# A change to a kernel

A Trainium2 kernel in Tile. Each change is traced through the code before it is run; then its result is given, and at the end why.

## The inputs

From the reference program:

~~~python
D_MODEL = 1024
BATCH = 1
SEQ = 256
DEPTH = 2
DEC_BATCH = 8
DEC_SEQ = 8
PAST_LEN = 1024
PAGE_SIZE = 128
SSM_GROUP = 16
SSM_GROUPS = D_MODEL // SSM_GROUP
SSM_STATE = 64
DT_MIN = 1e-3
DT_MAX = 1e-1
MLA_HEADS = 8
QK_NOPE = 128
QK_ROPE = 64
V_HEAD = 128
KV_LORA = 256
Q_LORA = 384
ROPE_BASE = 10000.0
Q_BLOCK = 128
MLA_SCALE = (QK_NOPE + QK_ROPE) ** -0.5
MEM_TOKENS = 256
MEM_HEADS = 4
MEM_HEAD_DIM = D_MODEL // MEM_HEADS
MEM_SCALE = MEM_HEAD_DIM ** -0.5
D_FF = 4 * D_MODEL
EPS = 1e-6
kernel_name = 'yoco_s5_mla_memory_decoder_step'
~~~

The reference program's inputs, by name, type and shape:

~~~text
x_prompt: float32 [1, 256, 1024]
x_sample: float32 [8, 8, 1024]
cache_ssm_re: float32 [1, 8, 64, 64]
cache_ssm_im: float32 [1, 8, 64, 64]
cache_kv_latent: float32 [80, 128, 256]
cache_k_rope: float32 [80, 128, 64]
cache_mem_k: float32 [2, 8, 256, 4, 256]
cache_mem_v: float32 [2, 8, 256, 4, 256]
page_table: int32 [8, 8]
mem_prompt: float32 [1, 256, 1024]
norm_mix_pre: float32 [2, 1024]
norm_mix_post: float32 [2, 1024]
norm_mem_pre: float32 [2, 1024]
norm_mem_post: float32 [2, 1024]
norm_mlp_pre: float32 [2, 1024]
norm_mlp_post: float32 [2, 1024]
mem_in_norm: float32 [2, 1024]
w_mem_q: float32 [2, 1024, 1024]
w_mem_k: float32 [2, 1024, 1024]
w_mem_v: float32 [2, 1024, 1024]
w_mem_o: float32 [2, 1024, 1024]
w_mlp_up: float32 [2, 1024, 4096]
w_mlp_down: float32 [2, 4096, 1024]
ssm_a_re: float32 [1, 64, 64]
ssm_a_im: float32 [1, 64, 64]
ssm_log_dt: float32 [1, 64]
ssm_b_re: float32 [1, 64, 64, 16]
ssm_b_im: float32 [1, 64, 64, 16]
ssm_c_re: float32 [1, 64, 16, 64]
ssm_c_im: float32 [1, 64, 16, 64]
ssm_d: float32 [1, 1024]
w_glu: float32 [1, 1024, 2048]
kv_in_norm: float32 [1024]
w_dkv: float32 [1024, 256]
kv_latent_norm: float32 [256]
w_kr: float32 [1024, 64]
w_uk: float32 [256, 8, 128]
w_uv: float32 [256, 8, 128]
w_dq: float32 [1, 1024, 384]
q_norm: float32 [1, 384]
w_uq: float32 [1, 384, 8, 192]
w_o: float32 [1, 1024, 1024]
~~~

## The kernel

This version passes the check below. Parts that the changes do not touch are left out, as marked.

~~~python
from contextlib import ExitStack
import numpy as np
import concourse.bass as bass
import concourse.bacc as bacc
import concourse.tile as tile
from concourse import mybir
from concourse.bass_utils import run_bass_kernel_spmd
F32 = mybir.dt.float32
F32R = mybir.dt.float32r
I32 = mybir.dt.int32
AF = mybir.ActivationFunctionType
ALU = mybir.AluOpType
AX = mybir.AxisListType
PSUM = bass.MemoryType.PSUM
D = 1024
KD = D // 128
SEQ = 256
DB = 8
DS = 8
NT = SEQ + DB * DS
NS = DB * DS
PAST = 1024
PAGE = 128
NPG = PAST // PAGE
G, N, K = 64, 64, 16
L = DS
NC_P = SEQ // L
NCH = NC_P + DB
# ... lines 29 to 32 left out
MT = 256
MH = 4
FF = 4096
# ... lines 36 to 70 left out
def sub_ap(ap, offset, dims):
    return bass.AP(tensor=ap.tensor, offset=ap.offset + offset, ap=[list(ap.ap[0])] + [list(d) for d in dims])
class Trunk:
    def __init__(self, tc, I, O):
        self.tc, self.nc, self.I, self.O = tc, tc.nc, I, O
        self.mark = lambda name: None
# ... lines 77 to 80 left out
    def transpose(self, out, in_):
        b = in_.base_partition() if hasattr(in_, 'base_partition') else 0
        k = in_.shape[0]
        self.nc.tensor.transpose(out, in_, self.ident[b:b + k, b:b + k])
# ... lines 85 to 101 left out
        ps = self.ps_tp.tile([128, 512], F32, name="ss", tag="tp")
# ... lines 103 to 106 left out
    def rsqrt(self, ss, dim, extra=None, tag="r"):
        nc = self.nc
        n = ss.shape[1]
        rt = self.sm.tile([128, n], F32, name="rt", tag="rt" + tag, bufs=1)
        if extra is None:
            nc.scalar.activation(rt, ss, AF.Sqrt, bias=self.eps, scale=1.0 / dim)
        else:
            v = self.sm.tile([128, n], F32, name="rv", tag="rt" + tag, bufs=1)
            nc.vector.scalar_tensor_tensor(v, ss, 1.0 / dim, extra, op0=ALU.mult, op1=ALU.add)
            rt = self.sm.tile([128, n], F32, name="rt2", tag="rw", bufs=1)
# ... lines 117 to 122 left out
        raw = self.wp.tile([128, 1024], F32, name="wraw", bufs=self.WB[0])
        for shaper, src in srcs:
            nc.sync.dma_start(shaper(raw), src)
        hi = self.wp.tile([128, 1024], F32R, name="whi", bufs=self.WB[1])
# ... lines 127 to 131 left out
        nc.tensor.matmul(ps, wh, xh, start=start, stop=False)
        nc.tensor.matmul(ps, wh, xl, start=False, stop=False)
        nc.tensor.matmul(ps, wl, xh, start=False, stop=stop)
    def dense(self, W, KT, nb, xh, xl, evac, Gs, n=NT, pairs=None):
        Wv = W.rearrange("(k p) c -> p k c", p=128)
        b0 = 0
        gi = 0
        while b0 < nb:
# ... lines 140 to 143 left out
            for k0 in range(0, KT, kc):
# ... lines 145 to 148 left out
                else:
                    hw = w // 2
                    c0 = b0 // 2 * 128
# ... lines 152 to 162 left out
    def update(self, y, r, gpost, pres, stat=True):
        nc, h = self.nc, self.h
        st = self.stat_new()
        for j in range(KD):
# ... lines 167 to 169 left out
            for g, hi, lo in pres:
                nc.scalar.activation(hi[:, j, :], h[:, j, :], AF.Copy, scale=g(j))
                nc.vector.scalar_tensor_tensor(lo[:, j, :], h[:, j, :], g(j), hi[:, j, :].bitcast(F32),
                                               op0=ALU.mult, op1=ALU.subtract)
            if stat:
                self.stat_add(st, h[:, j, :])
        return st
    def gain(self, name, layer):
        base = (GAINS.index(name) * 2 + layer) * KD
        return lambda j: self.gT[:, base + j:base + j + 1]
    def xbuf(self):
        xh = self.xp.tile([128, KD, NT], F32R, name="xh")
        xl = self.xp.tile([128, KD, NT], F32R, name="xl")
        return xh, xl
    def build(self):
        tc, nc, I, O = self.tc, self.nc, self.I, self.O
        with ExitStack() as ctx:
            pool = lambda name, bufs=1, **k: ctx.enter_context(tc.tile_pool(name=name, bufs=bufs, **k))
            self.cp = pool("const")
            self.hp = pool("resid")
            self.sm = pool("small")
            self.wp = pool("weights")
            self.xp = pool("x")
# ... lines 193 to 199 stand in the diff
            self.ones = cp.tile([128, 128], F32, name="ones")
            nc.vector.memset(self.ones, 1.0)
            self.eps = cp.tile([128, 1], F32, name="eps")
# ... lines 203 to 210 left out
            ps = self.ps_tp.tile([128, 512], F32, name="gps", tag="tp")
            self.transpose(ps[:, :125], gn)
            nc.vector.tensor_copy(self.gT[:, :125], ps[:, :125])
            self.h = self.hp.tile([128, KD, NT], F32, name="h")
# ... lines 215 to 228 stand in the diff
    def load_x(self):
        nc, I, h = self.nc, self.I, self.h
        xt = []
        for i in range(3):
            t = self.wp.tile([128, 1024], F32, name="wraw", bufs=self.WB[0])
# ... lines 234 to 237 left out
            xt.append(t)
        st = self.stat_new()
        for j in range(KD):
            ps = self.ps_tp.tile([128, 512], F32, name="xps", tag="tp")
# ... lines 242 to 244 left out
            nc.vector.tensor_copy(h[:, j, :], ps[:, :NT])
            self.stat_add(st, h[:, j, :])
        self.r_x, _ = self.rsqrt(self.stat_sum(st), D)
    def store_y(self):
        nc, O, h = self.nc, self.O, self.h
        for i in range(3):
            n = 128 if i < 2 else NS
            t = self.wp.tile([128, 1024], F32, name="wraw", bufs=self.WB[0])
            for q in range(2):
                ps = self.ps_tp.tile([128, 512], F32, name="yps", tag="tp")
# ... lines 255 to 258 left out
                else:
                    nc.scalar.activation(t[:n, q * 512:(q + 1) * 512], ps[:n, :], AF.Copy)
            if i < 2:
                nc.sync.dma_start(O[0][0, i * 128:(i + 1) * 128, :], t)
            else:
                nc.sync.dma_start(O[1].rearrange("b t d -> (b t) d"), t[:NS])
    def mem_prepare(self, mp, g, xh, xl):
        nc, I = self.nc, self.I
        mt = []
        for i in range(2):
            t = self.wp.tile([128, 1024], F32, name="wraw", bufs=self.WB[0])
            nc.sync.dma_start(t, I['mem_prompt'][0, i * 128:(i + 1) * 128, :])
            mt.append(t)
        st = self.stat_new(MT)
        for j in range(KD):
            ps = self.ps_tp.tile([128, 512], F32, name="mps", tag="tp")
            for i in range(2):
                self.transpose(ps[:, i * 128:(i + 1) * 128], mt[i][:, j * 128:(j + 1) * 128])
            m = ps[:, :MT]
            nc.scalar.activation(xh[:, j, :MT], m, AF.Copy, scale=g(j))
            nc.vector.scalar_tensor_tensor(xl[:, j, :MT], m, g(j), xh[:, j, :MT].bitcast(F32),
                                           op0=ALU.mult, op1=ALU.subtract)
            self.stat_add(st, m)
        self.r_mem = mp.tile([128, MT], F32, name="r_mem")
        rt = mp.tile([128, MT], F32, name="rt_mem")
        nc.scalar.activation(rt, self.stat_sum(st), AF.Sqrt, bias=self.eps, scale=1.0 / D)
        nc.vector.reciprocal(self.r_mem, rt)
        self.r_memc = mp.tile([128, 2], F32, name="r_memc")
        ps = self.ps_tp.tile([128, 512], F32, name="mps2", tag="tp")
        for i in range(2):
            self.transpose(ps[:, i:i + 1], self.r_mem[0:1, i * 128:(i + 1) * 128])
        nc.vector.tensor_copy(self.r_memc, ps[:, 0:2])
    def mem_kv(self, l, mp):
        nc, I, O = self.nc, self.I, self.O
        xh, xl = self.xbuf()
# ... lines 294 to 300 stand in the diff
        Wv = I['w_mem_v'][l].rearrange("(k p) c -> p k c", p=128)
        for half in range(2):
            pv = [self.ps_mm.tile([128, 512], F32, name="mm", tag="mm") for _ in range(2)]
            for k0 in range(0, KD, 2):
                hi, lo = self.load_chunk([(lambda t: t.rearrange("p (k c) -> p k c", c=512),
                                           Wv[:, k0:k0 + 2, half * 512:(half + 1) * 512])], 1024)
                for kk in range(2):
                    k = k0 + kk
                    s = slice(kk * 512, (kk + 1) * 512)
# ... lines 310 to 318 stand in the diff
                ps = self.ps_tp.tile([128, 512], F32, name="kps", tag="tp")
                for j in range(4):
# ... lines 321 to 327 stand in the diff
        eng.tensor_sub(outr, t1, t2)
# ... lines 329 to 342 stand in the diff
        with tc.tile_pool(name="ybuf", bufs=1) as yp:
            y = yp.tile([128, KD, NT], F32, name="y")
            st = self.stat_new()
            z1 = {}
            def evac(b, ps):
                grp, o = divmod(b, 4)
                if o < 2:
                    z1[o] = ps
                else:
                    j = grp * 2 + o - 2
                    sg = self.small("t_up", bufs=2)
                    nc.scalar.activation(sg, ps, AF.Sigmoid)
                    nc.vector.tensor_mul(y[:, j, :], z1[o - 2], sg)
                    self.stat_add(st, y[:, j, :])
            self.dense(I['w_glu'][0], KD, 2 * KD, lambda k: xh[:, k, :], lambda k: xl[:, k, :], evac, [4], pairs=D)
            r, _ = self.rsqrt(self.stat_sum(st), D)
            self.x = self.xbuf()
# ... lines 360 to 394 stand in the diff
        V.tensor_mul(w(3), ar, dt)
        A.activation(mag, w(3), AF.Exp)
        V.tensor_mul(ang, ai, dt)
        V.tensor_scalar(w(4), ang, 1.0 / (2 * np.pi), MAGIC, op0=ALU.mult, op1=ALU.add)
        V.tensor_scalar(w(4), w(4), MAGIC, None, op0=ALU.subtract)
        V.scalar_tensor_tensor(w(5), w(4), -C1, ang, op0=ALU.mult, op1=ALU.add)
        V.scalar_tensor_tensor(w(5), w(4), -C2, w(5), op0=ALU.mult, op1=ALU.add)
        V.scalar_tensor_tensor(w(5), w(4), -C3, w(5), op0=ALU.mult, op1=ALU.add)
        V.tensor_scalar(w(5), w(5), PI_IN, -PI_IN, op0=ALU.min, op1=ALU.max)
        A.activation(w(6), w(5), AF.Sin)
# ... lines 405 to 462 stand in the diff
        nc.sync.dma_start(gxn, I['norm_mix_pre'][0].rearrange("(g k) -> g k", k=K))
        V.tensor_copy(gx, gxn[:, None, :].to_broadcast([G, 8, K]))
        ps = tp("gups")
        self.transpose(ps[:, :G], gx.rearrange("g s k -> g (s k)"))
        V.tensor_copy(gU, ps[:, :G])
        dn = sp.tile([4, 4, 4, 32], F32, name="dn")
        V.memset(dn, 0.0)
        for hq in range(4):
            for q in range(4):
                g0 = (q // 2) * 32 + hq * 8 + (q % 2) * 4
                nc.sync.dma_start(dn[:, hq, q, 0:K], I['ssm_d'][0, g0 * K:(g0 + 4) * K].rearrange("(j k) -> j k", k=K))
        ps = tp("dps")
        for hq in range(4):
            self.transpose(ps[:, hq * 4:(hq + 1) * 4], dn[:, hq].rearrange("j q k -> j (q k)"))
        dT = sp.tile([128, 4, 4], F32, name="dT")
        V.tensor_copy(dT, ps[:, :16].rearrange("p (a b) -> p a b", a=4))
        dg = sp.tile([128, K], F32, name="dg")
        V.tensor_add(dg, self.ident[:, 0:K], self.ident[:, 32:32 + K])
        V.tensor_add(dg, dg, self.ident[:, 64:64 + K])
        V.tensor_add(dg, dg, self.ident[:, 96:96 + K])
        ps = tp("rps")
        for t in range(L):
# ... lines 485 to 502 stand in the diff
                for gl in range(8):
                    self.transpose(ps[:, gl * NCH:(gl + 1) * NCH], xr[:, gl].rearrange("p s k -> p (s k)"))
                g0 = hh * 32 + hq * 8
# ... lines 506 to 648 stand in the diff
                for s in range(L):
                    self.transpose(ps[:, s * NCH:(s + 1) * NCH],
                                   yc[hh * 64:hh * 64 + NCH, s].rearrange("c g k -> c (g k)"))
                j = hh * 4 + hq
                gt = self.small("t_up", bufs=2)
# ... lines 654 to 659 stand in the diff
        nc.vector.tensor_reduce(mx, ps, op=ALU.max, axis=AX.X)
        nc.vector.tensor_scalar(mx, mx, -scale, None, op0=ALU.mult)
        e = pool.tile([128, n], F32, name="e", bufs=3)
        s = pool.tile([128, 1], F32, name="s", bufs=4)
        nc.scalar.activation(e, ps, AF.Exp, bias=mx, scale=scale, accum_out=s)
        rs = pool.tile([128, 1], F32, name="rs", bufs=4)
        nc.vector.reciprocal(rs, s)
# ... lines 667 to 673 stand in the diff
        at = lambda name: self.ps_at.tile([128, 512], F32, name=name, tag="at")
        xh, xl = self.x
        r = self.r_next
# ... lines 677 to 682 stand in the diff
                V.tensor_mul(q[:, b, :], ps[:, :SEQ], r[:, :SEQ])
                V.tensor_mul(sub_ap(qm, b * 256, [[128, 2], [40, 4], [1, 8]]),
                             ps[:, SEQ:].rearrange("p (j i t) -> p j i t", j=2, i=4),
                             r[:, SEQ:].rearrange("p (j i t) -> p j i t", j=2, i=4))
            self.dense(I['w_mem_q'][l], KD, KD, lambda k: xh[:, k, :], lambda k: xl[:, k, :], evac, [4, 2])
            oh, ol = self.xbuf()
            self.mark(f'mas{l}')
            for j in range(2):
                sps = at("sps")
                vb = []
                for i in range(4):
                    b = 4 * j + i
                    kn = ap.tile([128, 2, D], F32, name="kn", bufs=2)
                    nc.sync.dma_start(kn, I['cache_mem_k'][l, b].rearrange("(i p) h d -> p i (h d)", p=128))
                    vv = ap.tile([128, 2, D], F32, name="vn", bufs=4)
                    nc.sync.dma_start(vv, I['cache_mem_v'][l, b].rearrange("(i p) h d -> p i (h d)", p=128))
                    vb.append(vv)
                    ktb = ap.tile([128, KD, MT], F32, name="ktb", bufs=2)
                    for b2 in range(4):
# ... lines 702 to 706 left out
                        dst = ktb[:, b2 * 2:b2 * 2 + 2, :].rearrange("p x m -> p (x m)")
# ... lines 708 to 739 left out
                src = ps[:, :256].rearrange("p (d h c) -> p h d c", d=2, h=4)
# ... lines 741 to 744 left out
            self.mark(f'map{l}')
            for h in range(MH):
                pt = ap.tile([128, 2, SEQ], F32, name="ptp", bufs=2)
                for qt in range(2):
                    sps = at("pps")
                    for db in range(2):
                        nc.tensor.matmul(sps[:, :MT], q[:, h * 2 + db, qt * 128:(qt + 1) * 128], kt[:, h * 2 + db, :],
                                         start=db == 0, stop=db == 1)
                    e, _ = self.softmax(ap, sps[:, :MT], MT, MEM_SCALE)
                    ps = tp("ptq")
                    for m in range(2):
                        self.transpose(ps[:, m * 128:(m + 1) * 128], e[:, m * 128:(m + 1) * 128])
                    A.activation(pt[:, :, qt * 128:(qt + 1) * 128], ps[:, :256].rearrange("p (m c) -> p m c", m=2), AF.Copy)
                for db in range(2):
# ... lines 759 to 761 left out
                                         start=m == 0, stop=m == 1)
                    b = h * 2 + db
# ... lines 764 to 770 stand in the diff
        nc = self.nc
        st = self.stat_new()
        def evac(b, ps):
            nc.scalar.activation(y[:, b, :], ps, AF.Copy)
            self.stat_add(st, ps)
        fh = oh if callable(oh) else (lambda k: oh[:, k, :])
        fl = ol if callable(ol) else (lambda k: ol[:, k, :])
        self.dense(W, KT, KD, fh, fl, evac, [2])
        self.mark('upd')
        r, _ = self.rsqrt(self.stat_sum(st), D, extra=extra)
        pres = []
        if pre is not None:
            self.x = self.xbuf()
            pres = [(self.gain(pre, l),) + tuple(self.x)]
        st = self.update(y, r, self.gain(post, l), pres, stat=not last)
        if not last:
            self.r_next, self.rt_next = self.rsqrt(self.stat_sum(st), D)
    def mlp(self, l):
        tc, nc, I = self.tc, self.nc, self.I
        V, A = nc.vector, nc.scalar
        xh, xl = self.x
        with tc.tile_pool(name="mlp", bufs=1) as hp:
# ... lines 793 to 797 left out
            hh = hp.tile([128, FF // 128, NT], F32R, name="hh")
# ... lines 799 to 811 left out
    def mla(self):
        tc, nc, I, O = self.tc, self.nc, self.I, self.O
        V, A = nc.vector, nc.scalar
        tp = lambda name: self.ps_tp.tile([128, 512], F32, name=name, tag="tp")
        at = lambda name: self.ps_at.tile([128, 512], F32, name=name, tag="at")
        h = self.h
        r, rt = self.r_next, self.rt_next
        with ExitStack() as ctx:
            pool = lambda name, bufs=1, **k: ctx.enter_context(tc.tile_pool(name=name, bufs=bufs, **k))
            mp = pool("mla")
# ... lines 822 to 836 left out
            with tc.tile_pool(name="mla1", bufs=1) as m1:
# ... lines 838 to 851 left out
                xh, xl = self.xbuf()
# ... lines 853 to 861 left out
                st = self.stat_new()
# ... lines 863 to 895 left out
                xh, xl = self.xbuf()
# ... lines 897 to 904 left out
                def evac_q(b, ps):
                    gq = self.gT[:, 122 + b:123 + b]
# ... lines 907 to 914 left out
                    t = self.wp.tile([128, 1024], F32, name="wraw", bufs=self.WB[0])
# ... lines 916 to 924 left out
                for hp in range(4):
                    c0 = hp * 384
# ... lines 927 to 953 left out
            with tc.tile_pool(name="mla2", bufs=1) as m2:
# ... lines 955 to 975 left out
                for hp in range(4):
                    for rb in range(2):
                        ps = at("pv")
                        pv = ps.rearrange("p (h q) -> p h q", h=2)
                        rc = slice(rb * 128, (rb + 1) * 128)
                        hs = slice(hp * 2, hp * 2 + 2)
# ... lines 982 to 986 left out
            with tc.tile_pool(name="mla3", bufs=1) as m3:
                self.mark('mla_s')
                qs_ = m3.tile([128, DB, HEADS, DS], F32, name="qs")
                for p in range(2):
                    src = qr[p * 64:(p + 1) * 64, :, SEQ:].rearrange("d hh (b t) -> d b hh t", t=DS)
                    for o in range(2):
                        dst = qs_[o * 64:(o + 1) * 64].rearrange("d b (hh p) t -> d b hh p t", p=2)[:, :, :, p, :]
# ... lines 994 to 996 left out
                for pr in range(4):
# ... lines 998 to 1001 left out
                    for bi in range(2):
# ... lines 1003 to 1005 left out
                        for pg in range(NPG):
                            i = b * NPG + pg
                            with ExitStack() as after:
                                if prev is not None:
                                    after.enter_context(tc.issue_after(prev.ins))
                                pv = nc.sync.value_load(pt[0:1, i:i + 1], min_val=0, max_val=clat.shape[0] - 1)
# ... lines 1012 to 1015 left out
                        for half in range(2):
                            for rb in range(2):
# ... lines 1018 to 1021 left out
                                dst = lt[:, rb, half * 512:(half + 1) * 512]
# ... lines 1023 to 1044 left out
                    pb = m3.tile([128, PAST + NS], F32, name="pb", bufs=1)
# ... lines 1046 to 1058 left out
                    for c0, cn in ((0, 4), (4, 4), (8, 1)):
# ... lines 1060 to 1063 left out
                        dst = ptS[:rows, c0:c0 + cn, :].rearrange("p a b -> p (a b)")
# ... lines 1065 to 1112 left out
def kernel(**inputs):
    nc = bacc.Bacc("TRN2", target_bir_lowering=False, num_devices=1)
    arrays, I, O = {}, {}, []
    host = {n: inputs[n] for n in INPUTS}
    host.update(shape_constants())
    for name, a in host.items():
        a = np.ascontiguousarray(a)
        arrays[f"in_{name}"] = a
        I[name] = nc.dram_tensor(f"in_{name}", a.shape, mybir.dt.from_np(a.dtype), kind="ExternalInput").ap()
# ... lines 1122 to 1127 left out
~~~

## The check

Each version is built for the chip and then run in the instruction-level simulator with its race detector on. The run must end, and the outputs must be finite and agree with the reference within bounds. A version can fail by a data race, a semaphore race, a deadlock, NaN or inf, wrong values, a read of memory that it has not written, or a refusal by the build. The simulator fills memory that was never written with NaN and refuses most reads of bytes that still belong to an earlier tile. Tile gives a tile its slot at its first write; tiles of one tag take their slots in the order in which the code first writes them, while other ready work may be reordered; a deadlock over slots is found when the kernel is built. The race detector takes semaphore waits and drains, with what follows from them, as order. Queue order serves between TensorE's matmuls and transposes, except in the row-tile case below; on another engine it does not order a compute instruction's write after an earlier compute instruction's read, whatever the distance. It also counts as data races, when nothing orders them, two engines on one PSUM bank and 32-partition quadrant, reads included; two matmuls from different row tiles of one tiling mode into one bank and quadrant; and two Pool instructions in which different Q7 cores both read or both write the same 16 partitions, the cores being counted from each operand's start partition. A wait on an engine's compute instruction covers its earlier compute instructions. Most reads of SBUF or PSUM bytes last written under another tensor's name are refused, padding included.

## Change 1, to the kernel above

~~~diff
--- before.py
+++ after.py
@@ -193,7 +193,7 @@
             self.ps_mm = pool("ps_mm", 4, space=PSUM)
             self.ps_tp = pool("ps_tp", 2, space=PSUM)
             self.ps_at = pool("ps_at", 2, space=PSUM)
-            self.WB = (4, 2, 2)
+            self.WB = (3, 2, 2)
             cp = self.cp
             self.ident = cp.tile([128, 128], F32, name="ident")
             nc.sync.dma_start(self.ident, I['c_ident'])
@@ -215,14 +215,14 @@
             self.mark('load_x')
             self.load_x()
             with tc.tile_pool(name="memkv", bufs=1) as mp:
-                kt, v = self.mem_kv(0, mp)
-                self.s5()
-                self.mem_attention(0, kt, v)
+                self.s5(lambda: self.mem_kv(0, mp))
+                kt = self.kv0
+                self.mem_attention(0, kt)
             self.mlp(0)
             with tc.tile_pool(name="memkv1", bufs=1) as mp:
-                kt, v = self.mem_kv(1, mp)
+                kt = self.mem_kv(1, mp)
                 self.mla()
-                self.mem_attention(1, kt, v)
+                self.mem_attention(1, kt)
             self.mlp(1)
             self.mark('store')
             self.store_y()
@@ -294,7 +294,6 @@
         self.mark(f'memkv{l}')
         self.mem_prepare(mp, self.gain('mem_in_norm', l), xh, xl)
         kt = mp.tile([128, KD, MT], F32, name="kt")
-        v = mp.tile([128, 2, D], F32, name="v")
         def evac(b, ps):
             nc.vector.tensor_mul(kt[:, b, :], ps, self.r_mem)
         self.dense(I['w_mem_k'][l], KD, KD, lambda k: xh[:, k, :MT], lambda k: xl[:, k, :MT], evac, [2], n=MT)
@@ -310,9 +309,10 @@
                     for i in range(2):
                         ms = slice(i * 128, (i + 1) * 128)
                         self.mm3(pv[i], xh[:, k, ms], xl[:, k, ms], hi[:, s], lo[:, s], k == 0, k == KD - 1)
+            t = self.wp.tile([128, 1024], F32, name="wraw", bufs=self.WB[0]).rearrange("p (i c) -> p i c", i=2)
             for i in range(2):
-                nc.scalar.activation(v[:, i, half * 512:(half + 1) * 512], pv[i], AF.Copy, scale=self.r_memc[:, i:i + 1])
-        nc.scalar.dma_start(O[11][l, 0].rearrange("(i p) h d -> p i (h d)", p=128), v)
+                nc.scalar.activation(t[:, i], pv[i], AF.Copy, scale=self.r_memc[:, i:i + 1])
+            nc.scalar.dma_start(O[11][l, 0].rearrange("(i p) h d -> p i (h d)", p=128)[:, :, half * 512:(half + 1) * 512], t)
         for i in range(2):
             t = self.wp.tile([128, 1024], F32, name="wraw", bufs=self.WB[0])
             for q in range(2):
@@ -321,7 +321,7 @@
                     self.transpose(ps[:, j * 128:(j + 1) * 128], kt[:, q * 4 + j, i * 128:(i + 1) * 128])
                 nc.scalar.activation(t[:, q * 512:(q + 1) * 512], ps, AF.Copy)
             nc.scalar.dma_start(O[10][l, 0, i * 128:(i + 1) * 128].rearrange("p h d -> p (h d)"), t)
-        return kt, v
+        return kt
     def cmul(self, eng, outr, outi, ar, ai, br, bi, t1, t2):
         eng.tensor_mul(t1, ar, br)
         eng.tensor_mul(t2, ai, bi)
@@ -329,14 +329,13 @@
         eng.tensor_mul(t1, ar, bi)
         eng.tensor_mul(t2, ai, br)
         eng.tensor_add(outi, t1, t2)
-    def s5(self):
+    def s5(self, fill):
         tc, nc, I, O = self.tc, self.nc, self.I, self.O
         y = None
         with ExitStack() as ctx:
             pool = lambda name, bufs=1, **k: ctx.enter_context(tc.tile_pool(name=name, bufs=bufs, **k))
-            sp = pool("s5")
-            s8 = pool("s5_8k", 3)
-            self.s5_scan(sp, s8)
+            self.s5_scan(pool("s5"), pool)
+            self.kv0 = fill()
         xh, xl = self.gh, self.gl
         self.mark('glu')
         yp = ctx_y = None
@@ -360,35 +359,37 @@
             st = self.update(y, r, self.gain('norm_mix_post', 0),
                              [(self.gain('norm_mem_pre', 0),) + tuple(self.x)])
             self.r_next, _ = self.rsqrt(self.stat_sum(st), D)
-    def s5_scan(self, sp, s8):
-        nc, I, O = self.nc, self.I, self.O
+    def s5_scan(self, sp, pool):
+        tc, nc, I, O = self.tc, self.nc, self.I, self.O
         V, A = nc.vector, nc.scalar
         tp = lambda name: self.ps_tp.tile([128, 512], F32, name=name, tag="tp")
         at = lambda name: self.ps_at.tile([128, 512], F32, name=name, tag="at")
         self.mark('s5par')
-        an = sp.tile([32, 3, 128], F32, name="an")
-        nc.sync.dma_start(an[:, 0].rearrange("p (h n) -> p h n", h=2), I['ssm_a_re'][0].rearrange("(h g) n -> g h n", h=2))
-        nc.sync.dma_start(an[:, 1].rearrange("p (h n) -> p h n", h=2), I['ssm_a_im'][0].rearrange("(h g) n -> g h n", h=2))
-        ld = sp.tile([32, 2], F32, name="ld")
-        nc.sync.dma_start(ld, I['ssm_log_dt'][0].rearrange("(h g) -> g h", h=2))
-        V.tensor_copy(an[:, 2].rearrange("p (h n) -> p h n", h=2), ld[:, :, None].to_broadcast([32, 2, N]))
+        par = tc.tile_pool(name="s5par", bufs=1)
+        pp = par.__enter__()
+        an = pp.tile([G, 3, 2, N], F32, name="an")
+        ld = pp.tile([G, 1], F32, name="ld")
+        for d in range(2):
+            nc.sync.dma_start(an[:, 0, d], I['ssm_a_re'][0])
+            nc.sync.dma_start(an[:, 1, d], I['ssm_a_im'][0])
+        nc.sync.dma_start(ld, I['ssm_log_dt'].rearrange("l g -> g l"))
+        V.tensor_copy(an[:, 2], ld[:, :, None].to_broadcast([G, 2, N]))
         nat = {}
         for nm in ('ssm_b_re', 'ssm_b_im', 'ssm_c_re', 'ssm_c_im'):
-            t = s8.tile([32, 2048], F32, name="nat", tag="s8")
-            if '_b_' in nm:
-                nc.sync.dma_start(t.rearrange("p (h x) -> p h x", h=2), I[nm][0].rearrange("(h g) a b -> g h (a b)", h=2))
-            else:
-                for hh in range(2):
-                    nc.sync.dma_start(t.rearrange("p (k h n) -> p k h n", k=K, h=2)[:, :, hh],
-                                      I[nm][0, hh * 32:(hh + 1) * 32])
+            t = pp.tile([G, 2048], F32, name="nat", bufs=4)
+            for d in range(2):
+                if '_b_' in nm:
+                    nc.sync.dma_start(t[:, d * 1024:(d + 1) * 1024], I[nm][0].rearrange("g n k -> g (n k)"))
+                else:
+                    nc.sync.dma_start(t.rearrange("p (k d n) -> p k d n", k=K, d=2)[:, :, d], I[nm][0])
             nat[nm] = t
-        AR = sp.tile([128, 3, 32], F32, name="AR")
+        AR = pp.tile([128, 3, G], F32, name="AR")
         ps = tp("aps")
         for i in range(3):
-            self.transpose(ps[:, i * 32:(i + 1) * 32], an[:, i])
-        V.tensor_copy(AR, ps[:, :96].rearrange("p (i g) -> p i g", i=3))
+            self.transpose(ps[:, i * G:(i + 1) * G], an[:, i].rearrange("p d n -> p (d n)"))
+        V.tensor_copy(AR, ps[:, :3 * G].rearrange("p (i g) -> p i g", i=3))
         ar, ai = AR[:, 0], AR[:, 1]
-        W = sp.tile([128, 16, 32], F32, name="W")
+        W = pp.tile([128, 10, G], F32, name="W")
         w = lambda i: W[:, i]
         dt, mag, ang = w(0), w(1), w(2)
         A.activation(dt, AR[:, 2], AF.Exp)
@@ -405,58 +406,73 @@
         A.activation(w(7), w(5), AF.Sin, scale=0.5)
         V.tensor_mul(w(8), w(7), w(7))
         V.tensor_scalar(w(8), w(8), -2.0, 1.0, op0=ALU.mult, op1=ALU.add)
-        PR = sp.tile([128, 9, 32], F32, name="PR")
-        PI = sp.tile([128, 9, 32], F32, name="PI")
+        PR = pp.tile([128, 9, G], F32, name="PR")
+        PI = pp.tile([128, 9, G], F32, name="PI")
         V.memset(PR[:, 0], 1.0)
         V.memset(PI[:, 0], 0.0)
         V.tensor_mul(PR[:, 1], mag, w(8))
         V.tensor_mul(PI[:, 1], mag, w(6))
-        T1 = sp.tile([128, 4, 32], F32, name="T1")
-        T2 = sp.tile([128, 4, 32], F32, name="T2")
-        bc = lambda ap, m: ap[:, None, :].to_broadcast([128, m, 32])
+        T1 = pp.tile([128, 8, G], F32, name="T1")
+        T2 = pp.tile([128, 8, G], F32, name="T2")
+        bc = lambda ap, m: ap[:, None, :].to_broadcast([128, m, G])
         for m in (1, 2, 4):
             self.cmul(V, PR[:, m + 1:2 * m + 1], PI[:, m + 1:2 * m + 1], PR[:, 1:m + 1], PI[:, 1:m + 1],
                       bc(PR[:, m], m), bc(PI[:, m], m), T1[:, :m], T2[:, :m])
-        PRr = sp.tile([128, 32, 8], F32, name="PRr")
-        PIr = sp.tile([128, 32, 8], F32, name="PIr")
-        for s in range(L):
-            V.tensor_copy(PRr[:, :, s], PR[:, 7 - s])
-            V.tensor_copy(PIr[:, :, s], PI[:, 7 - s])
-        V.tensor_mul(w(9), ar, ar)
-        V.tensor_mul(w(10), ai, ai)
-        V.tensor_add(w(9), w(9), w(10))
-        V.reciprocal(w(10), w(9))
-        V.tensor_scalar(w(11), PR[:, 1], -1.0, None, op0=ALU.add)
-        V.tensor_mul(w(12), w(11), ar)
-        V.tensor_mul(w(13), PI[:, 1], ai)
-        V.tensor_add(w(12), w(12), w(13))
-        V.tensor_mul(w(12), w(12), w(10))
-        V.tensor_mul(w(13), PI[:, 1], ar)
-        V.tensor_mul(w(14), w(11), ai)
-        V.tensor_sub(w(13), w(13), w(14))
-        V.tensor_mul(w(13), w(13), w(10))
-        cor, coi = w(12), w(13)
-        BB = s8.tile([128, 2, 32, K], F32, name="tq", tag="tmp4", bufs=2)
-        BR, BI = BB[:, 0], BB[:, 1]
-        CR = sp.tile([128, 32, K], F32, name="CR")
-        CI = sp.tile([128, 32, K], F32, name="CI")
-        pb = []
-        for nm, c in (('ssm_b_re', False), ('ssm_b_im', False), ('ssm_c_re', True), ('ssm_c_im', True)):
-            p = tp("bcps")
+        V.tensor_mul(w(0), ar, ar)
+        V.tensor_mul(w(1), ai, ai)
+        V.tensor_add(w(0), w(0), w(1))
+        V.reciprocal(w(1), w(0))
+        V.tensor_scalar(w(2), PR[:, 1], -1.0, None, op0=ALU.add)
+        V.tensor_mul(w(3), w(2), ar)
+        V.tensor_mul(w(4), PI[:, 1], ai)
+        V.tensor_add(w(3), w(3), w(4))
+        V.tensor_mul(w(8), w(3), w(1))
+        V.tensor_mul(w(3), PI[:, 1], ar)
+        V.tensor_mul(w(4), w(2), ai)
+        V.tensor_sub(w(3), w(3), w(4))
+        V.tensor_mul(w(9), w(3), w(1))
+        cor, coi = w(8), w(9)
+        top, bot = slice(0, 64), slice(64, 128)
+        QX = sp.tile([128, G, L], F32, name="QX")
+        QY = sp.tile([128, G, L], F32, name="QY")
+        X1 = sp.tile([128, 9, G], F32, name="X1")
+        Y1 = sp.tile([128, 9, G], F32, name="Y1")
+        A.activation(X1[top], PR[top], AF.Copy)
+        A.activation(X1[bot], PI[bot], AF.Copy)
+        A.activation(Y1[top], PI[top], AF.Copy, scale=-1.0)
+        A.activation(Y1[bot], PR[bot], AF.Copy)
+        rev = lambda ap: sub_ap(ap, L - 1, [[-1, L], [L, G]])
+        cb = lambda ap: ap[:, None, :].to_broadcast([128, L, G])
+        V.tensor_mul(T1, X1[:, :L], cb(cor))
+        V.tensor_mul(T2, Y1[:, :L], cb(coi))
+        V.tensor_add(rev(QX), T1, T2)
+        V.tensor_mul(T1, Y1[:, :L], cb(cor))
+        V.tensor_mul(T2, X1[:, :L], cb(coi))
+        V.tensor_sub(rev(QY), T1, T2)
+        A.activation(X1[bot], PI[bot], AF.Copy, scale=-1.0)
+        A.activation(Y1[bot], PR[bot], AF.Copy, scale=-1.0)
+        a8r = sp.tile([128, 2, 32], F32, name="a8r")
+        a8i = sp.tile([128, 2, 32], F32, name="a8i")
+        for hs, go in ((top, 0), (bot, 32)):
+            gs = slice(go, go + 32)
+            V.tensor_copy(a8r[hs], PR[hs, 8, None, gs].to_broadcast([64, 2, 32]))
+            V.tensor_scalar(a8i[hs, 0], PI[hs, 8, gs], -1.0, None, op0=ALU.mult)
+            V.tensor_copy(a8i[hs, 1], PI[hs, 8, gs])
+        mats = {}
+        for nm in ('ssm_b_re', 'ssm_b_im', 'ssm_c_re', 'ssm_c_im'):
+            if '_re' in nm:
+                mm_ = sp.tile([128, 2, G * K + 12 * L], F32, name="m_" + nm[4], tag="bmat" if '_b_' in nm else "cmat")
+            m = mm_[:, int('_im' in nm), :G * K].rearrange("p (g k) -> p g k", k=K)
             t = nat[nm]
-            for k in range(K):
-                src = t[:, k * 128:(k + 1) * 128] if c else t.rearrange("p (n k) -> p n k", k=K)[:, :, k]
-                self.transpose(p[:, k * 32:(k + 1) * 32], src)
-            pv = p.rearrange("p (k g) -> p g k", k=K)
-            if c:
-                A.activation(CR if nm == 'ssm_c_re' else CI, pv, AF.Copy)
-            else:
-                A.activation(BR if nm == 'ssm_b_re' else BI, pv, AF.Copy)
-        tb = s8.tile([128, 2, 32, K], F32, name="tq", tag="tmp4", bufs=2)
-        bR = sp.tile([128, 32, K], F32, name="bR")
-        bI = sp.tile([128, 32, K], F32, name="bI")
-        cb = lambda ap: ap[:, :, None].to_broadcast([128, 32, K])
-        self.cmul(V, bR, bI, cb(cor), cb(coi), BR, BI, tb[:, 0], tb[:, 1])
+            for half in range(2):
+                p = tp("bcps")
+                for x in range(8):
+                    k = half * 8 + x
+                    src = t.rearrange("p (n k) -> p n k", k=K)[:, :, k] if '_b_' in nm else t[:, k * 128:(k + 1) * 128]
+                    self.transpose(p[:, x * G:(x + 1) * G], src)
+                A.activation(m[:, :, half * 8:half * 8 + 8], p.rearrange("p (k g) -> p g k", k=8), AF.Copy)
+            mats[nm] = m
+        BR, BI, CR, CI = (mats[nm] for nm in ('ssm_b_re', 'ssm_b_im', 'ssm_c_re', 'ssm_c_im'))
         gU = sp.tile([128, G], F32, name="gU")
         gx = sp.tile([G, 8, K], F32, name="gx")
         gxn = sp.tile([G, K], F32, name="gxn")
@@ -485,18 +501,20 @@
             self.transpose(ps[:NCH, t:t + 1], self.r_x[0:1, t::L])
         rC = sp.tile([NCH, L], F32, name="rC")
         V.tensor_copy(rC, ps[:NCH, :L])
+        par.__exit__(None, None, None)
+        s8 = pool("s5w")
         self.mark('s5U')
         U = sp.tile([128, G * NCH + 24], F32, name="U")
         V.memset(U[:, G * NCH:], 0.0)
         UG = U[:, :G * NCH].rearrange("p (g c) -> p g c", c=NCH)
         for hq in range(4):
-            xc = s8.tile([NCH, L, 2, 128], F32, name="xc", tag="s8")
+            xc = s8.tile([NCH, L, 2, 128], F32, name="xc", tag="s8", bufs=2)
             for hh in range(2):
                 cs = hh * 512 + hq * 128
                 nc.scalar.dma_start(xc[:NC_P, :, hh], I['x_prompt'][0].rearrange("(c s) d -> c s d", s=L)[:, :, cs:cs + 128])
                 nc.scalar.dma_start(xc[NC_P:, :, hh], I['x_sample'][:, :, cs:cs + 128])
             for hh in range(2):
-                xr = s8.tile([NCH, 8, L, K], F32, name="tq", tag="tmp4", bufs=2)
+                xr = s8.tile([NCH, 8, L, K], F32, name="tq", tag="tmp4", bufs=3)
                 V.tensor_mul(xr, xc[:, :, hh].rearrange("p s (g k) -> p g s k", k=K),
                              rC[:, None, :, None].to_broadcast([NCH, 8, L, K]))
                 ps = tp("ups")
@@ -506,143 +524,118 @@
                 V.tensor_mul(UG[:, g0:g0 + 8], ps[:, :NT].rearrange("p (g c) -> p g c", c=NCH),
                              gU[:, g0:g0 + 8, None].to_broadcast([128, 8, NCH]))
         self.mark('s5R')
-        HW = 32 * NCH + 24
-        H = sp.tile([128, 2, HW], F32, name="H")
-        Hv = H[:, :, :32 * NCH].rearrange("p r (g c) -> p r g c", c=NCH)
+        H = sp.tile([128, 2, 32, NCH], F32, name="H")
         F = sp.tile([128, 2, 32, 1 + DB], F32, name="F")
-        V.memset(H[:, :, 32 * NCH:], 0.0)
-        V.memset(Hv[:, :, :, 0], 0.0)
+        V.memset(H[:, :, :, 0], 0.0)
         for ri, nm in enumerate(('cache_ssm_re', 'cache_ssm_im')):
-            hn = s8.tile([32, DB, 2, N], F32, name="hn", tag="s8")
+            hn = s8.tile([32, DB, 2, N], F32, name="hn", tag="s8", bufs=2)
             for hh in range(2):
                 nc.scalar.dma_start(hn[:, :, hh], I[nm][0, :, hh * 32:(hh + 1) * 32].rearrange("b g n -> g b n"))
             ps = tp("h0ps")
             for b in range(DB):
-                self.transpose(ps[:, b * 32:(b + 1) * 32], hn[:, b])
-            A.activation(Hv[:, ri, :, NC_P:], ps[:, :256].rearrange("p (b g) -> p g b", b=DB), AF.Copy)
+                self.transpose(ps[:, b * 32:(b + 1) * 32], hn[:, b].rearrange("p h n -> p (h n)"))
+            A.activation(H[:, ri, :, NC_P:], ps[:, :256].rearrange("p (b g) -> p g b", b=DB), AF.Copy)
+        p4 = lambda ap, gs: ap[:, gs, :, None].to_broadcast([128, 8, L, K])
+        b4 = lambda ap, gs: ap[:, gs, None, :].to_broadcast([128, 8, L, K])
+        bz = sp.tile([128, 65 * K], F32, name="bz")
+        nc.gpsimd.memset(bz[:, 64 * K:], 0.0)
         for hq in range(4):
-            gs = slice(8 * hq, 8 * hq + 8)
-            rb = s8.tile([128, 2, 8, L, K], F32, name="rb", tag="s8")
-            t1 = s8.tile([128, 8, L, K], F32, name="tq", tag="tmp4", bufs=2)
-            t2 = s8.tile([128, 8, L, K], F32, name="tq", tag="tmp4", bufs=2)
-            b4 = lambda ap: ap[:, gs, None, :].to_broadcast([128, 8, L, K])
-            p4 = lambda ap: ap[:, gs, :, None].to_broadcast([128, 8, L, K])
-            self.cmul(V, rb[:, 0], rb[:, 1], b4(bR), b4(bI), p4(PRr), p4(PIr), t1, t2)
-            rt = s8.tile([128, 2, 8, 128], F32, name="rt", tag="s8")
-            for ri in range(2):
+            rt = s8.tile([128, 2, 8, 128], F32, name="rt", tag="s8", bufs=2)
+            for hh in range(2):
+                gs = slice(hh * 32 + 8 * hq, hh * 32 + 8 * hq + 8)
+                rb = s8.tile([128, 8, L, K], F32, name="tq", tag="tmp4", bufs=3)
+                t1 = s8.tile([128, 8, L, K], F32, name="tq", tag="tmp4", bufs=3)
+                V.tensor_mul(rb, b4(BR, gs), p4(QX, gs))
+                V.tensor_mul(t1, b4(BI, gs), p4(QY, gs))
+                V.tensor_add(rb, rb, t1)
+                b0 = (hq * 16 + hh * 8) * K
+                A.activation(bz[:, b0:b0 + 8 * K].rearrange("p (g k) -> p g k", k=K), rb[:, :, L - 1], AF.Copy)
                 for half in range(2):
                     ps = tp("rps")
                     for x in range(4):
-                        self.transpose(ps[:, x * 128:(x + 1) * 128],
-                                       rb[:, ri, half * 4 + x].rearrange("p s k -> p (s k)"))
-                    A.activation(rt[:, ri, half * 4:half * 4 + 4], ps.rearrange("p (x c) -> p x c", x=4), AF.Copy)
+                        self.transpose(ps[:, x * 128:(x + 1) * 128], rb[:, half * 4 + x].rearrange("p s k -> p (s k)"))
+                    A.activation(rt[:, hh, half * 4:half * 4 + 4], ps.rearrange("p (x c) -> p x c", x=4), AF.Copy)
             for ri in range(2):
                 ps = at("sps")
                 for gl in range(8):
                     for hh in range(2):
                         g = hh * 32 + hq * 8 + gl
                         nc.tensor.matmul(ps[hh * 64:(hh + 1) * 64, gl * NCH:(gl + 1) * NCH],
-                                         rt[:, ri, gl, hh * 64:(hh + 1) * 64], UG[:, g], start=True, stop=True)
+                                         rt[:, hh, gl, ri * 64:(ri + 1) * 64], UG[:, g], start=True, stop=True)
                 psv = ps[:, :NT].rearrange("p (g c) -> p g c", c=NCH)
-                V.tensor_copy(Hv[:, ri, gs, 1:NC_P], psv[:, :, 0:NC_P - 1])
-                V.tensor_copy(F[:, ri, gs, :], psv[:, :, NC_P - 1:])
-        self.mark('s5rec')
-        a8r = sp.tile([128, 2, 32], F32, name="a8r")
-        a8i = sp.tile([128, 2, 32], F32, name="a8i")
-        for ri in range(2):
-            V.tensor_copy(a8r[:, ri], PR[:, 8])
-        V.tensor_scalar(a8i[:, 0], PI[:, 8], -1.0, None, op0=ALU.mult)
-        V.tensor_copy(a8i[:, 1], PI[:, 8])
-        m1 = sp.tile([128, 2, 32], F32, name="m1", bufs=2)
-        for c in range(1, NC_P):
-            src = Hv[:, :, :, c]
-            dst = Hv[:, :, :, c + 1] if c < NC_P - 1 else F[:, :, :, 0]
-            m1 = sp.tile([128, 2, 32], F32, name="m1", bufs=2)
-            m2 = sp.tile([128, 2, 32], F32, name="m2", bufs=2)
-            V.tensor_mul(m2[:, 0], Hv[:, 1, :, c], a8i[:, 0])
-            V.tensor_mul(m2[:, 1], Hv[:, 0, :, c], a8i[:, 1])
-            V.tensor_mul(m1, src, a8r)
-            V.tensor_add(m2, m2, dst)
-            V.tensor_add(dst, m1, m2)
-        tf = [sp.tile([128, 32, DB], F32, name=f"tf{i}") for i in range(2)]
-        a8 = lambda ap: ap[:, :, None].to_broadcast([128, 32, DB])
-        hr, hi_ = Hv[:, 0, :, NC_P:], Hv[:, 1, :, NC_P:]
-        V.tensor_mul(tf[0], hr, a8(PR[:, 8]))
-        V.tensor_mul(tf[1], hi_, a8(a8i[:, 0]))
-        V.tensor_add(tf[0], tf[0], tf[1])
-        V.tensor_add(F[:, 0, :, 1:], F[:, 0, :, 1:], tf[0])
-        V.tensor_mul(tf[0], hr, a8(PI[:, 8]))
-        V.tensor_mul(tf[1], hi_, a8(PR[:, 8]))
-        V.tensor_add(tf[0], tf[0], tf[1])
-        V.tensor_add(F[:, 1, :, 1:], F[:, 1, :, 1:], tf[0])
-        for ri in range(2):
-            fo = s8.tile([32, 1 + DB, 2, N], F32, name="fo", tag="s8")
-            for c0, cn in ((0, 1), (1, 4), (5, 4)):
-                ps = tp("fps")
-                for c in range(cn):
-                    self.transpose(ps[:32, c * 128:(c + 1) * 128], F[:, ri, :, c0 + c])
-                A.activation(fo[:, c0:c0 + cn], ps[:32, :cn * 128].rearrange("p (c h n) -> p c h n", c=cn, h=2), AF.Copy)
+                gq = slice(8 * hq, 8 * hq + 8)
+                A.activation(H[:, ri, gq, 1:NC_P], psv[:, :, 0:NC_P - 1], AF.Copy)
+                A.activation(F[:, ri, gq, :], psv[:, :, NC_P - 1:], AF.Copy)
+        def out_side(hq):
+            ca = []
+            q4 = lambda ap, gs: ap[:, 1:9, gs].rearrange("p t g -> p g t")[:, :, :, None].to_broadcast([128, 8, L, K])
+            E = nc.gpsimd
             for hh in range(2):
-                nc.scalar.dma_start(O[2 + ri][0, 0, hh * 32:(hh + 1) * 32], fo[:, 0, hh])
-                nc.scalar.dma_start(O[4 + ri][0, :, hh * 32:(hh + 1) * 32].rearrange("b g n -> g b n"), fo[:, 1:, hh])
-        self.mark('s5out')
-        self.gh, self.gl = self.xbuf()
-        for hq in range(4):
-            gs = slice(8 * hq, 8 * hq + 8)
-            ca = s8.tile([128, 2, 8, 9, K], F32, name="ca", tag="ca", bufs=2)
-            t1 = s8.tile([128, 8, L, K], F32, name="tq", tag="tmp4", bufs=2)
-            t2 = s8.tile([128, 8, L, K], F32, name="tq", tag="tmp4", bufs=2)
-            E = nc.gpsimd
-            c4 = lambda ap: ap[:, gs, None, :].to_broadcast([128, 8, L, K])
-            q4 = lambda ap: ap[:, 1:9, gs].rearrange("p t g -> p g t")[:, :, :, None].to_broadcast([128, 8, L, K])
-            A.activation(ca[:, 0, :, 0], CR[:, gs], AF.Copy)
-            A.activation(ca[:, 1, :, 0], CI[:, gs], AF.Copy, scale=-1.0)
-            E.tensor_mul(t1, c4(CR), q4(PR))
-            E.tensor_mul(t2, c4(CI), q4(PI))
-            E.tensor_sub(ca[:, 0, :, 1:], t1, t2)
-            E.tensor_mul(t1, c4(CR), q4(PI))
-            E.tensor_mul(t2, c4(CI), q4(PR))
-            V.scalar_tensor_tensor(ca[:, 1, :, 1:], t1, -1.0, t2, op0=ALU.mult, op1=ALU.subtract)
-            bz = s8.tile([128, 2, 8, 32], F32, name="bz", tag="bz", bufs=1)
-            nc.gpsimd.memset(bz[:, :, :, K:], 0.0)
-            A.activation(bz[:, 0, :, :K], bR[:, gs], AF.Copy)
-            A.activation(bz[:, 1, :, :K], bI[:, gs], AF.Copy)
+                gs = slice(hh * 32 + 8 * hq, hh * 32 + 8 * hq + 8)
+                c = s8.tile([128, 8, 9, K], F32, name="ca", tag="ca", bufs=3)
+                ca.append(c)
+                A.activation(c[top, :, 0], CR[top, gs], AF.Copy)
+                A.activation(c[bot, :, 0], CI[bot, gs], AF.Copy, scale=-1.0)
+                t1 = s8.tile([128, 8, L, K], F32, name="tq", tag="tmp4", bufs=3)
+                E.tensor_mul(c[:, :, 1:], b4(CR, gs), q4(X1, gs))
+                E.tensor_mul(t1, b4(CI, gs), q4(Y1, gs))
+                E.tensor_add(c[:, :, 1:], c[:, :, 1:], t1)
             ps = at("kps")
             for j in range(4):
                 for q in range(4):
                     u = q * 4 + j
-                    hh, gl = divmod(u, 8)
-                    for ri in range(2):
-                        nc.tensor.matmul(ps[q * 32:(q + 1) * 32, j * 128:(j + 1) * 128],
-                                         bz[hh * 64:(hh + 1) * 64, ri, gl, :],
-                                         ca[hh * 64:(hh + 1) * 64, ri, gl, 0:L, :],
-                                         start=ri == 0, stop=ri == 1)
+                    nc.tensor.matmul(ps[q * 32:(q + 1) * 32, j * 128:(j + 1) * 128], bz[:, (hq * 16 + u) * K:(hq * 16 + u) * K + 32],
+                                     ca[u // 8][:, u % 8, 0:L, :], start=True, stop=True)
             kk = s8.tile([128, L, 4, K], F32, name="kk", tag="kk", bufs=1)
             A.activation(kk, ps.rearrange("p (j t k) -> p t j k", j=4, t=L), AF.Copy)
             dd = s8.tile([128, 4, K], F32, name="dd", tag="dd", bufs=1)
             V.tensor_mul(dd, dT[:, hq, :, None].to_broadcast([128, 4, K]), dg[:, None, :].to_broadcast([128, 4, K]))
             V.tensor_add(kk[:, 0], kk[:, 0], dd)
-            tt = s8.tile([128, L, 16, K], F32, name="tt", tag="s8")
+            tt = s8.tile([128, L, 16, K], F32, name="tt", tag="tt", bufs=2)
             nc.gpsimd.memset(tt, 0.0)
             for s in range(L):
                 for q in range(4):
                     nc.sync.dma_start(tt[s * K:(s + 1) * K, s:, q * 4:(q + 1) * 4, :],
                                       kk[q * 32:q * 32 + K, 0:L - s])
-            yc = s8.tile([128, L, 8, K], F32, name="yc", tag="yc", bufs=1)
+            return ca, tt
+        self.mark('s5out')
+        sides = [out_side(0), out_side(1)]
+        self.mark('s5rec')
+        neg = lambda c: sub_ap(H, 32 * NCH + c, [[-32 * NCH, 2], [NCH, 32]])
+        for c in range(1, NC_P):
+            src = H[:, :, :, c]
+            dst = H[:, :, :, c + 1] if c < NC_P - 1 else F[:, :, :, 0]
+            m1 = sp.tile([128, 2, 32], F32, name="m1", bufs=2)
+            m2 = sp.tile([128, 2, 32], F32, name="m2", bufs=2)
+            V.tensor_mul(m2, neg(c), a8i)
+            V.tensor_mul(m1, src, a8r)
+            V.tensor_add(m2, m2, dst)
+            V.tensor_add(dst, m1, m2)
+        HW = G * NCH
+        HS = sp.tile([128, HW + 24], F32, name="HS", tag="bmat")
+        V.memset(HS[:, HW:], 0.0)
+        HV = HS[:, :HW].rearrange("p (h g c) -> p h g c", h=2, c=NCH)
+        A.activation(HV[bot, 0], H[top, 1], AF.Copy)
+        V.tensor_copy(HV[top, 0], H[top, 0])
+        A.activation(HV[top, 1], H[bot, 0], AF.Copy)
+        V.tensor_copy(HV[bot, 1], H[bot, 1])
+        self.mark('s5out')
+        self.gh, self.gl = self.xbuf()
+        for hq in range(4):
+            ca, tt = sides[hq] if hq < 2 else out_side(hq)
+            yc = s8.tile([128, L, 8, K], F32, name="tq", tag="tmp4", bufs=3)
             for half in range(2):
                 ps = at("yps")
                 for x in range(4):
                     gl = half * 4 + x
-                    for hh in range(2):
-                        g = hh * 32 + hq * 8 + gl
-                        o = ps[hh * 64:(hh + 1) * 64, x * 128:(x + 1) * 128]
-                        nc.tensor.matmul(o, U[:, g * NCH:g * NCH + 64], tt[:, :, hh * 8 + gl, :], start=True, stop=False)
-                    for ri in range(2):
+                    for st in range(2):
                         for hh in range(2):
+                            g = hh * 32 + hq * 8 + gl
                             o = ps[hh * 64:(hh + 1) * 64, x * 128:(x + 1) * 128]
-                            hc = (hq * 8 + gl) * NCH
-                            nc.tensor.matmul(o, H[hh * 64:(hh + 1) * 64, ri, hc:hc + 64],
-                                             ca[hh * 64:(hh + 1) * 64, ri, gl, 1:, :], start=False, stop=ri == 1)
+                            if st == 0:
+                                nc.tensor.matmul(o, U[:, g * NCH:g * NCH + 64], tt[:, :, hh * 8 + gl, :], start=True, stop=False)
+                            else:
+                                nc.tensor.matmul(o, HS[:, g * NCH:g * NCH + 64], ca[hh][:, gl, 1:, :], start=False, stop=True)
                 A.activation(yc[:, :, half * 4:half * 4 + 4, :], ps.rearrange("p (x s k) -> p s x k", x=4, s=L), AF.Copy)
             for hh in range(2):
                 ps = tp("ytp")
@@ -654,6 +647,28 @@
                 A.activation(gt.rearrange("p (c s) -> p c s", s=L),
                              ps[:, :NT].rearrange("p (s c) -> p c s", s=L), AF.Gelu)
                 self.split(self.gh[:, j, :], self.gl[:, j, :], gt)
+        self.mark('s5fin')
+        tf = [sp.tile([128, 32, DB], F32, name=f"tf{i}") for i in range(2)]
+        a8 = lambda ap: ap[:, :, None].to_broadcast([128, 32, DB])
+        hr, hi_ = H[:, 0, :, NC_P:], H[:, 1, :, NC_P:]
+        V.tensor_mul(tf[0], hr, a8(a8r[:, 0]))
+        V.tensor_mul(tf[1], hi_, a8(a8i[:, 0]))
+        V.tensor_add(tf[0], tf[0], tf[1])
+        V.tensor_add(F[:, 0, :, 1:], F[:, 0, :, 1:], tf[0])
+        V.tensor_mul(tf[0], hr, a8(a8i[:, 1]))
+        V.tensor_mul(tf[1], hi_, a8(a8r[:, 0]))
+        V.tensor_add(tf[0], tf[0], tf[1])
+        V.tensor_add(F[:, 1, :, 1:], F[:, 1, :, 1:], tf[0])
+        for ri in range(2):
+            fo = s8.tile([32, 1 + DB, 2, N], F32, name="fo", tag="s8", bufs=2)
+            for c0, cn in ((0, 1), (1, 4), (5, 4)):
+                ps = tp("fps")
+                for c in range(cn):
+                    self.transpose(ps[:32, c * 128:(c + 1) * 128], F[:, ri, :, c0 + c])
+                A.activation(fo[:, c0:c0 + cn], ps[:32, :cn * 128].rearrange("p (c h n) -> p c h n", c=cn, h=2), AF.Copy)
+            for hh in range(2):
+                nc.scalar.dma_start(O[2 + ri][0, 0, hh * 32:(hh + 1) * 32], fo[:, 0, hh])
+                nc.scalar.dma_start(O[4 + ri][0, :, hh * 32:(hh + 1) * 32].rearrange("b g n -> g b n"), fo[:, 1:, hh])
     def softmax(self, pool, ps, n, scale, norm=True):
         nc = self.nc
         mx = pool.tile([128, 1], F32, name="mx", bufs=4)
@@ -667,7 +682,7 @@
         if norm:
             nc.vector.tensor_scalar(e, e, rs, None, op0=ALU.mult)
         return e, rs
-    def mem_attention(self, l, kt, v):
+    def mem_attention(self, l, kt):
         tc, nc, I, O = self.tc, self.nc, self.I, self.O
         V, A = nc.vector, nc.scalar
         tp = lambda name: self.ps_tp.tile([128, 512], F32, name=name, tag="tp")
@@ -677,6 +692,8 @@
         with tc.tile_pool(name="ma", bufs=1) as ap:
             self.mark(f'mq{l}')
             q = ap.tile([128, KD, SEQ], F32, name="q")
+            v = ap.tile([128, 2, D], F32, name="v")
+            nc.sync.dma_start(v, O[11][l, 0].rearrange("(i p) h d -> p i (h d)", p=128))
             qm = ap.tile([128, KD, 256], F32, name="qm")
             nc.gpsimd.memset(qm, 0.0)
             def evac(b, ps):
@@ -764,7 +781,8 @@
                     A.activation(oh[:, b, :SEQ], ops[:, :SEQ], AF.Copy)
                     V.tensor_sub(ol[:, b, :SEQ], ops[:, :SEQ], oh[:, b, :SEQ].bitcast(F32))
             self.x = (oh, ol)
-            y = ap.tile([128, KD, NT], F32, name="y")
+        with tc.tile_pool(name="ybuf", bufs=1) as yp:
+            y = yp.tile([128, KD, NT], F32, name="y")
             self.mark(f'mo{l}')
             self.out_proj(I['w_mem_o'][l], KD, oh, ol, y, 'norm_mem_post', 'norm_mlp_pre', l)
     def out_proj(self, W, KT, oh, ol, y, post, pre, l, extra=None, last=False):
~~~

### Trace

1. The hunks, in order.
- Build: `self.WB` goes from (4, 2, 2) to (3, 2, 2), so `wraw` has 3 slots.
- Build body: `mem_kv(0, mp)` moves from before `self.s5()` into a callback; `v` is no longer passed.
- `mem_kv`: the `v` tile is gone; each half is staged in a `wraw` tile [128, 2, 512] and stored to `O[11]`. It returns `kt`.
- `s5`: `s5_scan` runs, then `self.kv0 = fill()`, then the glu.
- `s5_scan` parameters: pool `s5par`, with both 64-partition halves holding all 64 groups; `W` falls to 10 rows; new `QX`, `QY`, `X1`, `Y1`; `a8r`, `a8i` moved here from the recurrence; tags `bmat` and `cmat`.
- `s5_scan` body: pool `s5w`; `H` [128, 2, 32, 40]; `bz` [128, 1040]; `out_side` with `ca` bufs 3 and `tt` bufs 2; `HS` under tag `bmat`; yps matmuls over 128 rows; final state moved to the end.
- `mem_attention`: `v` is loaded from `O[11]`; `y` moves to pool `ybuf`.

2. `W` reuse. `dt, mag, ang = w(0), w(1), w(2)`. `mag`, `w(8)` and `w(6)` are read by `PR[:, 1]` and `PI[:, 1]` before `w(0)`, `w(1)`, `w(2)` and `w(8)` are rewritten. The results are `cor = w(8)` and `coi = w(9)`, the last row of 10. Nothing reads `w(10)` or above. Closed.

3. Do `QX` and `QY` give the old matrices? In the top half X = PR and Y = -PI, so QX = PR·cor - PI·coi, the real part, and QY = -PI·cor - PR·coi, minus the imaginary part. Then `rb` = BR·QX + BI·QY is the real part. In the bottom half X = PI and Y = PR, so `rb` is the imaginary part. `rev` has offset 7 and step -1: s = 0 lands at index 7 and s = 7 at index 0, so `QX[:, g, s]` holds power 7-s, as `PRr` did. Every address lies in 0..511 of the row. `rb[:, :, L - 1]` has power 0, which is the old bR/bI for `bz`. After the sign rewrites X1 = (PR, -PI) and Y1 = (-PI, -PR), so `c` is (CR·PR - CI·PI, -CR·PI - CI·PR), as before. The values agree.

4. `bz` and kps. `b0 = (hq * 16 + hh * 8) * K` matches `(hq * 16 + u) * K` with u = hh·8 + gl. The widest read, hq = 3 and u = 15, is columns 1008..1039, and 1024..1039 come from the memset. Columns 16..31 of each slice belong to a neighbouring group and give finite rows that the `tt` DMAs, reading `kk[q * 32:q * 32 + K]`, never take. All slices are written before the first `out_side`. Each product is one matmul with `start=True`, so there is no partial sum to lose.

5. The recurrence. `neg(c)` starts at 1280 + c and steps -1280, giving (im, re). Multiplied by (-PI8, PI8), this is the old `m2`. For c = 1 the addresses are 1281 + 40g and 1 + 40g; for c = 31 the destination is `F[:, :, :, 0]`. The a8 rows use groups 0..31 on top and 32..63 below, matching `H`.

6. `HS` and yps. `HV` has re on top and im below for both group halves, matching `ca[hh]`. The last stationary read is 63·40 + 64 = 2584 = HW + 24, exactly the width. Per x, both halves start and then both add, on different quadrants, before the next x starts; the PSUM page of the Trainium skill says a start clears only the bank in the written quadrants, so no open sum is broken. `HS` takes the `bmat` slot after the last `BR`/`BI` read in the earlier hq loop.

7. Does `ca` with 3 slots deadlock? `sides = [out_side(0), out_side(1)]` makes four tiles. The fourth waits for side 0's first tile, which the yps matmuls of hq = 0 release. Those need `HS`, `tt` of side 0, an `at` slot and a `tmp4` slot for `yc`. Side 1 may hold one `at` slot (its kps has begun with u = 0) and one `tmp4` slot (its t1). One `at` slot and two `tmp4` slots remain, and `tt` of side 0 has its own slot. The yps of hq = 0 can run ahead, so no cycle forms here.

8. Pool lifetimes. `s5par` closes after the nat transposes, and later code reads `a8r`, `a8i`, `X1`, `Y1`, `QX`, `QY` and the mats, all in `sp`. Nothing from `pp` is read after the close.

9. The moved `mem_kv(0)`. Near the end of `s5_scan`, `self.gh, self.gl = self.xbuf()` is filled by `self.split(...)`. Then `self.kv0 = fill()` enters `mem_kv`, which still begins `xh, xl = self.xbuf()`. After it comes `xh, xl = self.gh, self.gl`, and the glu dense reads them. `xbuf` makes tiles named `xh` and `xl` with no `bufs`, in `self.xp = pool("x")`, whose default is `bufs=1`. How many slots are there for two live pairs? One per name.

10. Can the second `xh` get its slot? Its first write is `nc.scalar.activation(xh[:, j, :MT], m, AF.Copy, scale=g(j))` at j = 0. The slot is held by `gh` until its last reader, the glu matmuls. So `mem_prepare` stops there, with mps occupying `tp` slots and both `mt` tiles in `wraw` unreleased, since j = 1..7 still need them.

11. Could the glu matmuls be scheduled first, as ready work was in step 7? They need their own `whi` tiles. `whi` has `self.WB[1]` = 2 slots, and tiles of one tag are first written in code order. `mem_kv` loads its chunks first: w_mem_k is 1024 by 1024, which in `whi` tiles of 128 by 1024 is at least 8 tiles, and w_mem_v has another 8 (2 halves, 4 chunks each). At most two of them can take slots, and each is released only by `mm3` matmuls reading `mem_kv`'s `xh`. Glu's first `whi` is thus behind at least 16 tiles. `wraw` blocks too: `mt` holds 2 of its 3 slots.

12. The cycle: `mem_kv` `xh` waits for `gh`'s release; that waits for the glu matmuls; those wait for glu's `whi`; that waits for the `mem_kv` `whi` tiles to be released by matmuls; and those wait for `mem_kv` `xh`. Before the change `mem_kv(0)` finished with its pair before `gh` was made, so one slot sufficed. `mem_kv(1)` stays clear of this: `mla` takes `h` and `self.r_next` and makes its own `xbuf`.

13. `v` from DRAM. `mem_attention` reads `O[11]` with a sync DMA after scalar DMAs wrote it in two column halves. The DMA page says queues do not order this and a completion wait does; Tile tracks accesses and generates the semaphores. The two halves cover all 1024 columns.

14. Space. `v` (8 KiB) leaves `memkv` and enters `ma`, where `y` (10 KiB) leaves. `wraw` loses 4 KiB. The total cannot be formed from the printed lines.

15. Ranking. The arithmetic, indices and PSUM groups hold. The `xh`/`xl` slot cycle does not depend on a schedule, because both the single slot and the `whi` order are fixed. It should be met as a slot deadlock while the kernel is built, before any value is computed. A space refusal is only a remote alternative.

Verdict before the run: it deadlocks (chance of passing: 4 in 100).

### Result

The version deadlocked.

~~~text
DeadlockException: Deadlock detected!
Tile wraw_1825 (needed by I-1826, InstDMACopy from kernel.py::125) is waiting for a slot of tag 'wraw' (without tag= or offset=, a tile's tag is its name) of pool 'weights' (bufs=3); all of that tag's slots are held by wraw_1650, wraw_1652, wraw_1795.
Tile whi_1797 (needed by I-1799, InstActivation from kernel.py::79) is waiting for a slot of tag 'whi' (without tag= or offset=, a tile's tag is its name) of pool 'weights' (bufs=2); all of that tag's slots are held by whi_1733, whi_1763.
Tile mps_1668 (needed by I-1669, InstMatmult from kernel.py::84) is waiting for a slot of tag 'tp' of pool 'ps_tp' (bufs=2); all of that tag's slots are held by mps_1654, mps_1661.
Tile xh_1648 (needed by I-1657, InstActivation from kernel.py::278) is waiting for a slot of tag 'xh' (without tag= or offset=, a tile's tag is its name) of pool 'x' (bufs=1); all of that tag's slots are held by xh_1204.
If the tiles on a line above must be live at the same time, raise bufs= for their tag or give some of them another tag.
  line 1142, in kernel: with tile.TileContext(nc) as tc:
~~~

## Trying a fix

Steps 9 to 12 found it: `xh_1648`, `mem_kv`'s, waits for the one `xh` slot, held by `xh_1204`, the `gh` pair; `whi_1733` and `whi_1763` fill `whi`. A repair must finish `mem_kv(0)`'s reads before `gh` is made; calling `fill` there adds no slot.

~~~diff
--- before.py
+++ after.py
@@ -335,6 +335,5 @@
         with ExitStack() as ctx:
             pool = lambda name, bufs=1, **k: ctx.enter_context(tc.tile_pool(name=name, bufs=bufs, **k))
-            self.s5_scan(pool("s5"), pool)
-            self.kv0 = fill()
+            self.s5_scan(pool("s5"), pool, fill)
         xh, xl = self.gh, self.gl
         self.mark('glu')
@@ -360,5 +359,5 @@
                              [(self.gain('norm_mem_pre', 0),) + tuple(self.x)])
             self.r_next, _ = self.rsqrt(self.stat_sum(st), D)
-    def s5_scan(self, sp, pool):
+    def s5_scan(self, sp, pool, fill):
         tc, nc, I, O = self.tc, self.nc, self.I, self.O
         V, A = nc.vector, nc.scalar
@@ -620,4 +619,5 @@
         A.activation(HV[top, 1], H[bot, 0], AF.Copy)
         V.tensor_copy(HV[bot, 1], H[bot, 1])
+        self.kv0 = fill()
         self.mark('s5out')
         self.gh, self.gl = self.xbuf()
~~~

The memory pair is now first in `xh` and `xl`; its readers need nothing written later, so `gh` can follow and the cycle is gone. `mem_kv` still stands after the recurrence, and no pool or count grows. Its `tp` tiles now precede `ytp`, but the yps matmuls that free `ca` need no `tp` tile. The remaining risk is a hidden fault: the space total, the reload of `O[11]`, or the stepped views of `H`. Chance of passing: 80 in 100.

The patched version passed the check.

The pass confirms that the moved call breaks the cycle. It cures the fault; the patched version was not run on a chip. "A repair must finish `mem_kv(0)`'s reads before `gh` is made" is too strong: by the order of the `xh` and `whi` tiles, the call could also stand between the glu `dense` and its `self.x = self.xbuf()`, which was not run. The filling of `gh` now waits for the matmuls of `mem_kv(0)` that read the one `xh` slot, as it did before change 1; the call itself stays after the recurrence. No run tested a hunk alone.

## Why change 1 failed

The rule that decides is the stated Tile rule: the tiles of one tag take their slots in the code order of their first writes. A tile that waits on one tag can thus hold up a tile of another tag that would free it. Before the change, `mem_kv(0, mp)` stood ahead of `self.s5()`, so the memory pair came first in `x` and its readers needed nothing from the scan.

On a chip. The build stops while the instructions are being ordered, so no program exists and nothing reaches a chip.

The trace in hindsight. The forecast was right, and steps 9 to 12 decided it. Step 10 has a false detail: "`mem_prepare` stops there" with "j = 1..7 still need them". Tag `tp` has 2 slots, so the j = 1 transposes could also run (`mps_1654`, `mps_1661`); `mps_1668`, j = 2, waits, and j = 2..7 still need the prompt tiles. In step 11 the count for w_mem_k rests on left-out `dense` lines; the 8 for w_mem_v recount from printed ones. The patched version keeps the `ca`, `bz`, `HS`, recurrence and `O[11]` code, so its pass settles the doubts of steps 3 to 7 and 13 for the simulator, and space in step 14.

To carry over. When a call is moved between the filling of a buffer and its readers, check whether the call needs a tag whose slots are all held until those readers have run, and whether those readers need another tag (here `whi`) that the call fills first.
